# A change to a kernel

A Trainium2 kernel in Tile for eight cores. Each change is traced through the code before it is run; then its result is given, and at the end why.

## The inputs

From the reference program:

~~~python
D_MODEL = 1024
BATCH = 1
SEQ = 256
DEPTH = 1
MLA_HEADS = 8
MLA_Q_LORA = 384
MLA_KV_LORA = 256
MLA_DN = 64
MLA_DR = 32
MLA_DV = 64
ROPE_THETA = 10000.0
Q_BLOCK = 128
SSM_HEADS = 16
SSM_HEAD_DIM = 64
SSM_D_INNER = SSM_HEADS * SSM_HEAD_DIM
SSM_GROUPS = 4
SSM_STATE = 64
SSM_CONV = 5
SSM_CHUNK = 128
SSM_CONV_DIM = SSM_D_INNER + 2 * SSM_GROUPS * SSM_STATE
CNV_CH = 512
CNV_WIDTH = 31
N_EXPERTS = 32
TOP_K = 4
D_FF = 1024
SWIGLU_LIMIT = 7.0
SWIGLU_ALPHA = 1.702
MOE_BLOCK = 128
DN_ALPHA = (2 * DEPTH) ** 0.25
DN_BETA = (8 * DEPTH) ** -0.25
IN_SIZES = (MLA_Q_LORA, MLA_KV_LORA, MLA_DR,
            SSM_D_INNER, SSM_CONV_DIM, 2 * SSM_HEADS,
            CNV_CH, CNV_CH,
            3 * D_MODEL)
N_IN = sum(IN_SIZES)
kernel_name = "hybrid_mla_ssd_conformer_moe_deepnorm"
~~~

The reference program's inputs, by name, type and shape, before any split over the cores:

~~~text
x: bfloat16 [1, 256, 1024]
w_in: bfloat16 [1, 1024, 7360]
b_in: bfloat16 [1, 7360]
mla_q_norm: bfloat16 [1, 384]
mla_kv_norm: bfloat16 [1, 256]
mla_w_uq: bfloat16 [1, 384, 768]
mla_w_ukv: bfloat16 [1, 256, 1024]
w_br_attn: bfloat16 [1, 512, 1024]
ssm_conv_w: bfloat16 [1, 5, 1536]
ssm_conv_b: bfloat16 [1, 1536]
ssm_dt_bias: bfloat16 [1, 2, 16]
ssm_a_log: bfloat16 [1, 2, 16]
ssm_d: bfloat16 [1, 16]
ssm_norm: bfloat16 [1, 1024]
w_br_ssm: bfloat16 [1, 1024, 1024]
cnv_dw_w: bfloat16 [1, 31, 512]
cnv_dw_b: bfloat16 [1, 512]
cnv_ln_g: bfloat16 [1, 512]
cnv_ln_b: bfloat16 [1, 512]
w_br_conv: bfloat16 [1, 512, 1024]
b_br_conv: bfloat16 [1, 1024]
w_out: bfloat16 [1, 1024, 1024]
ln1_g: bfloat16 [1, 1024]
ln1_b: bfloat16 [1, 1024]
router_w: bfloat16 [1, 1024, 32]
router_b: bfloat16 [1, 32]
moe_w_gate_up: bfloat16 [1, 32, 1024, 2048]
moe_b_gate_up: bfloat16 [1, 32, 2048]
moe_w_down: bfloat16 [1, 32, 1024, 1024]
moe_b_down: bfloat16 [1, 32, 1024]
ln2_g: bfloat16 [1, 1024]
ln2_b: bfloat16 [1, 1024]
~~~

## The kernel

This version passes the check below. Parts that the changes do not touch are left out, as marked.

~~~python
import ml_dtypes
import numpy as np
import concourse.bass as bass
from concourse import mybir
BF = mybir.dt.bfloat16
F32 = mybir.dt.float32
H = mybir.dt.float16
I32 = mybir.dt.int32
ALU = mybir.AluOpType
ACT = mybir.ActivationFunctionType
AX = mybir.AxisListType
EIGHT = ("core_a", "core_b", "hbm")
GROUPS = [list(range(8))]
ALPHA = 2.0 ** 0.25
C = 96
def input_shard_spec():
    s = EIGHT
    return {
        "mla_q_norm": (None, s), "mla_kv_norm": (None, s),
        "mla_w_uq": (None, None, s), "mla_w_ukv": (None, None, s),
        "w_br_attn": (None, None, s), "w_br_ssm": (None, None, s), "w_br_conv": (None, None, s),
        "ssm_dt_bias": (None, None, s), "ssm_a_log": (None, None, s), "ssm_d": (None, s), "ssm_norm": (None, s),
        "cnv_dw_w": (None, None, s), "cnv_dw_b": (None, s), "cnv_ln_g": (None, s), "cnv_ln_b": (None, s),
        "b_br_conv": (None, s), "w_out": (None, None, s),
        "moe_w_gate_up": (None, s, None, None), "moe_b_gate_up": (None, s, None),
        "moe_w_down": (None, s, None, None), "moe_b_down": (None, s, None),
    }
# ... lines 28 to 38 left out
    pos = (np.arange(256)[:, None] * 10000.0 ** (-np.arange(0, 32, 2) / 32.0)[None, :]).astype(np.float32)
# ... lines 40 to 47 left out
def kernel(tc, ins, outs):
    nc = tc.nc
    v, sc, gp, pe, sy = nc.vector, nc.scalar, nc.gpsimd, nc.tensor, nc.sync
# ... lines 51 to 54 left out
    pid_v = v.partition_id()
    win = ins["w_in"][0].rearrange("(k p) n -> p k n", p=128)
    b_in = ins["b_in"]
    def mm(out, l, r, first, last):
        return pe.matmul(out, lhsT=l, rhs=r, start=first, stop=last)
    def gather(out, src):
        with tc.collective(replica_groups=GROUPS, shared_outs=[out[:]], sems=1) as cc:
            (r,) = cc.sems
            inc = cc.remote_dma_broadcast_einops(out[:], src[:], remote_sem=r, repeat="R p f -> S p R f")
            cc.wait_inc(r, inc, acquire=[out[:]])
    def payload(pool, n, name, tag=""):
        snd = pool.tile([128, n], I32, name=name + "s")
        rcv = pool.tile([128, 8, n], I32, name=name + "r", tag=tag or name + "r")
        return snd, rcv
    wp = tc.alloc_tile_pool(name="wp", bufs=2)
    cp = tc.alloc_tile_pool(name="cp", bufs=1)
    pp = tc.alloc_tile_pool(name="pp", bufs=8, space=bass.MemoryType.PSUM)
    psum = [pp]
    def ps(shape, dt=F32, name="ps", tag="ps"):
        return psum[-1].tile(shape, dt, name=name, tag=tag)
    def warm(n, l, r):
        o = ps([128, 512], name="warm")
        for _ in range(n):
            mm(o[:], l, r, True, True)
    wgu, wdn = {}, {}
    def expert_tiles(e, pool):
        wgu[e] = pool.tile([128, 8, 2048], BF, name=f"wgu{e}", tag="wgu")
        wdn[e] = pool.tile([128, 8, 1024], BF, name=f"wdn{e}", tag="wdn")
    stream = []
    def paced(dst, src):
        d = sy.dma_start(out=dst, in_=src)
        shape = dst.shape
        size, run = 2, 2 * shape[-1]
        for n in shape:
            size *= n
        cost = size / (330e3 if run >= 512 else 180e3)
        k, tot = len(stream) - 1, 0.0
        while k >= 0 and tot < 2.4:
            tot += stream[k][1]
            k -= 1
        if k >= 0:
            tc.add_manual_dep(d.ins, stream[k][0].ins.name,
                              mybir.DependencyInfo(mybir.DependencyClass.Sync, mybir.DependencyReason.DATA),
                              reason="load stream depth")
        stream.append((d, cost))
    def load_gu(e):
        src = ins["moe_w_gate_up"][0, e].rearrange("(k p) n -> p k n", p=128)
        for k in range(8):
            for n in range(2):
                paced(wgu[e][:, k, n * 1024:n * 1024 + 1024], src[:, k, n * 1024:n * 1024 + 1024])
                if later:
                    row(*later.pop(0), sy)
    def load_dn(e):
        src = ins["moe_w_down"][0, e].rearrange("(k p) n -> p k n", p=128)
        for k in range(8):
            paced(wdn[e][:, k, :], src[:, k, :])
    cb = cp.tile([128, 896], BF, name="cb")
    cf = cp.tile([128, 128], F32, name="cf")
    ident = cp.tile([128, 128], F32, name="ident")
    identb, triu, tril, triu_s = (cb[:, 128 * q:128 * q + 128] for q in range(4))
    iota = cb[:, 512:512 + C]
    negu, negl = cb[:, 640:768], cb[:, 768:896]
    onesb = cp.tile([128, 128], BF, name="onesb")
    half = cp.tile([128, 16], F32, name="half")
    lnb = cp.tile([128, 2, 128], F32, name="lnb")
    vrd = cp.tile([32, 128], BF, name="vrd")
    x1own = cp.tile([128, 2, 128], F32, name="x1own")
    g4w = cp.tile([128, 8, 204], I32, name="g4w")
    g4 = g4w[:].bitcast(BF)
    cst = cp.tile([128, 2, 32], F32, name="cst")
    gbc = cp.tile([128, 16], F32, name="gbc")
    bgc = cp.tile([128, 64], F32, name="bgc")
    bgr = cp.tile([64, 128], BF, name="bgr")
    bdn = cp.tile([4, 1024], BF, name="bdn")
    identh = cp.tile([128, 128], H, name="identh")
    pb = tc.alloc_tile_pool(name="pb", bufs=1, side="right")
    p1 = tc.alloc_tile_pool(name="p1", bufs=1)
    def T(shape, dt, name, tag=""):
        return p1.tile(shape, dt, name=name, tag=tag or name)
    def B(shape, dt, name, tag=""):
        return pb.tile(shape, dt, name=name, tag=tag or name)
    sc.preload_act_table_set("natural_log_exp_and_others")
    xsb = T([128, 2, 1024], BF, "xsb", tag="tga")
    xv = ins["x"][0].rearrange("(t p) d -> p t d", p=128)
    sy.dma_start(out=xsb[:, 0, :], in_=xv[:, 0, :])
    sc.dma_start(out=cb[:, 0:128], in_=cb_d[:, 0:128])
    sc.dma_start(out=xsb[:, 1, :], in_=xv[:, 1, :])
    wc = T([128, 8, 96], BF, "wc")
    paced(wc[:, :, 0:48], win[:, :, bass.ds(pid * 48, 48)])
    paced(wc[:, :, 64:96], win[:, :, bass.ds(pid * 32 + 384, 32)])
    vra = T([128, 128], BF, "vra")
    vrb = T([128, 128], BF, "vrb")
    vrc = B([128, 128], BF, "vrc")
    for q in (vra[:], vrb[:], vrc[:]):
        gp.memset(q, 0.0)
    grp_g = pid_g // 2
    grp = pid // 2
    def row(dst, src, eng=None):
        (eng or gp).dma_start(out=dst, in_=src)
    row(vra[0:1, 0:48], b_in[0:1, bass.ds(pid * 48, 48)], sy)
    row(vra[0:1, 64:96], b_in[0:1, bass.ds(pid * 32 + 384, 32)], sy)
    row(vra[1:2, 0:48], ins["mla_q_norm"][0:1, :])
    row(vra[1:2, 64:96], ins["mla_kv_norm"][0:1, :])
# ... lines 158 to 162 left out
    sc.dma_start(out=cb[:, 128:896], in_=cb_d[:, 128:896])
    wdk = T([128, 8, 64], BF, "wdk")
    paced(wdk[:, :, 0:32], win[:, :, 640:672])
    paced(wdk[:, :, 32:64], win[:, :, 3232:3264])
    wag = T([128, 8, 2, 64], BF, "wag")
    paced(wag[:, :, 1, :], win[:, :, bass.ds(pid * 64 + 3776, 64)])
# ... lines 169 to 186 left out
    wbc = T([128, 8, 128], BF, "wbc", tag="d")
    paced(wbc[:, :, 0:64], win[:, :, bass.ds(grp * 64 + 2720, 64)])
    paced(wbc[:, :, 64:128], win[:, :, bass.ds(grp * 64 + 2976, 64)])
    row(vrb[9:10, :], ins["ssm_norm"][0:1, :], sy)
    row(vrb[10:11, 64:128], ins["cnv_ln_g"][0:1, :], sy)
    row(vrb[11:12, 64:128], ins["cnv_ln_b"][0:1, :], sy)
    row(cf[:], cf_d[:], sy)
    wqk = T([128, 8, 224], BF, "wqk")
    v.memset(wqk[:], 0.0)
    paced(wqk[0:48, :, 0:96], ins["mla_w_uq"][0].rearrange("(r p) f -> p r f", p=48))
    paced(wqk[64:96, :, 96:224], ins["mla_w_ukv"][0].rearrange("(r p) f -> p r f", p=32))
    wz = T([128, 8, 128], BF, "wz", tag="e")
    paced(wz[:], win[:, :, bass.ds(pid * 128 + 672, 128)])
    row(vrc[0:3, :], b_in[0:1, 4288:7360].rearrange("o (r c) -> (o r) c", c=1024)[:, bass.ds(pid * 128, 128)], sy)
    row(vrc[3:4, :], ins["b_br_conv"][0:1, :], sy)
    wg = B([128, 8, 3, 128], BF, "wg", tag="f")
    for j in range(3):
        paced(wg[:, :, j, :], win[:, :, bass.ds(pid * 128 + 4288 + 1024 * j, 128)])
    wb = B([128, 8, 128], BF, "wb")
    paced(wb[0:64], ins["w_br_attn"][0].rearrange("(r p) f -> p r f", p=64))
    paced(wb[64:128], ins["w_br_conv"][0].rearrange("(r p) f -> p r f", p=64))
    wbs = B([128, 8, 128], BF, "wbs")
    paced(wbs[:], ins["w_br_ssm"][0].rearrange("(r p) f -> p r f", p=128))
    wo = B([128, 8, 128], BF, "wo")
    paced(wo[:], ins["w_out"][0].rearrange("(r p) f -> p r f", p=128))
    xown = B([128, 2, 128], BF, "xown")
    paced(xown[:], xv[:, :, bass.ds(pid * 128, 128)])
    rwv = ins["router_w"][0].rearrange("(r p) e -> p r e", p=128)
    rwb = B([128, 8, 32], BF, "rwb")
    paced(rwb[:], rwv)
    rwo = B([128, 32], BF, "rwo")
    paced(rwo[:], ins["router_w"][0][bass.ds(pid * 128, 128), :])
    later = [(vrc[4:5, :], ins["ln1_g"][0:1, bass.ds(pid * 128, 128)]),
             (vrc[5:6, :], ins["ln1_b"][0:1, bass.ds(pid * 128, 128)]),
             (vrc[8:9, 0:32], ins["router_b"][0:1, :]),
             (vrd[0:8, :], ins["ln1_g"][0].rearrange("(r p) -> r p", p=128)),
             (vrd[8:16, :], ins["ln1_b"][0].rearrange("(r p) -> r p", p=128)),
             (vrd[16:24, :], ins["ln2_g"][0].rearrange("(r p) -> r p", p=128)),
             (vrd[24:32, :], ins["ln2_b"][0].rearrange("(r p) -> r p", p=128)),
             (bgr[:], ins["moe_b_gate_up"][0].rearrange("e (c p) -> (e c) p", p=128)),
             (bdn[:], ins["moe_b_down"][0])]
    for e in range(2):
        expert_tiles(e, wp)
        load_gu(e)
        load_dn(e)
    def bcast(out, vr_, r, c0, n, first, last):
        return mm(out, identb[:, r:r + 1].to_broadcast([128, 128]), vr_[:, c0:c0 + n], first, last)
    def bcast_k(out, vr_, r):
        return mm(out, identb[0:32, r:r + 1].to_broadcast([32, 128]), vr_[:, :], True, True)
    def colbias(out, vr_, r, c0, m, n, first, last):
        return mm(out, vr_[:, c0:c0 + m], identb[:, r:r + 1].to_broadcast([128, n]), first, last)
    v.memset(onesb[:], 1.0)
    v.memset(half[:], -0.5)
    v.memset(wc[:, :, 48:64], 0.0)
    v.tensor_copy(out=identh[:], in_=identb)
    ii = T([128, 64], BF, "ii")
    v.tensor_copy(out=ii[0:64, :], in_=identb[0:64, 0:64])
    v.tensor_copy(out=ii[64:128, :], in_=identb[64:128, 64:128])
    order1 = tc.manual_schedule(engines={mybir.EngineType.PE})
    order1.__enter__()
    xT = T([128, 8, 256], BF, "xT")
    for h in range(2):
        px = ps([128, 4, 256], BF)
        for k in range(4):
            for t in range(2):
                kk = 4 * h + k
                pe.transpose(out=px[:, k, t * 128:(t + 1) * 128], in_=xsb[:, t, kk * 128:(kk + 1) * 128], identity=identb)
        if h == 0:
            v.tensor_copy(out=xT[:, 0:4, :], in_=px[:])
        else:
            sc.copy(out=xT[:, 4:8, :], in_=px[:])
    def proj(w, m=128, last=True):
        o = ps([128, 256])
        for k in range(8):
            mm(o[0:m, :], w(k), xT[:, k, :], k == 0, last and k == 7)
        return o
    pay0w, cew = payload(p1, 132, "pay0")
    pay0, ce = pay0w[:].bitcast(H), cew[:].bitcast(H)
    gp.memset(pay0w[96:128, 0:128], 0)
    csq = T([96, 256], BF, "csq")
    pc = proj(lambda k: wc[:, k, :], 96)
    pva = ps([128, 128], BF)
    pe.transpose(out=pva[:], in_=vra[:], identity=identb)
    va = T([128, 2], F32, "va")
    v.tensor_copy(out=va[:], in_=pva[:, 0:2])
    sc.activation(out=csq[:], in_=pc[0:96, :], func=ACT.Square, bias=va[0:96, 0:1])
    v.tensor_scalar(out=pay0[0:96, 0:256], in0=pc[0:96, :], scalar1=va[0:96, 0:1], scalar2=va[0:96, 1:2],
                    op0=ALU.add, op1=ALU.mult)
# ... lines 275 to 291 left out
    sc.activation(out=nA[:], in_=dtb[:, 4:8], func=ACT.Exp)
# ... lines 293 to 301 left out
    sc.activation(out=dneg[:], in_=dneg[:], func=ACT.Exp)
    sc.activation(out=dneg[:], in_=dneg[:], func=ACT.Ln, bias=1.0)
# ... lines 304 to 309 left out
    sc.activation(out=ldt[:], in_=dt[:], func=ACT.Ln)
    abc = T([128, 2, 4, 128], H, "abc")
    gp.tensor_copy(out=abc[:].rearrange("p a b c -> p (a b) c"),
                   in_=av[:].rearrange("p a b -> p (a b)").unsqueeze(2).to_broadcast([128, 8, 128]))
    def rstd(dst, src, mul, eps):
        n = dst.shape[1]
        v.tensor_scalar(out=dst, in0=src, scalar1=mul, scalar2=eps, op0=ALU.mult, op1=ALU.add)
        gp.tensor_tensor(out=dst, in0=dst, in1=half[:, 0:n], op=ALU.pow)
# ... lines 318 to 335 left out
    gp.tensor_scalar(out=vrh[:], in0=vrb[:], scalar1=0.5, scalar2=None, op0=ALU.mult)
    def pre_conv(w, brow, name):
        o = proj(w)
        u = T([128, 260], H, name)
        gp.memset(u[:, 0:2], 0.0)
        gp.memset(u[:, 258:260], 0.0)
        sc.activation(out=u[:, 2:258], in_=o[:], func=ACT.Identity, bias=vc[:, brow:brow + 1])
        return u
    uxs = pre_conv(lambda k: wxs[:, k, :], 1, "uxs")
    ubc = pre_conv(lambda k: wbc[:, k, :], 2, "ubc")
    th = p1.tile([128, 256], F32, name="th", tag="slt", bufs=2)
    sc.activation(out=th[:], in_=pg[:], func=ACT.Tanh, bias=vh[:, 4:5], scale=0.5)
# ... lines 348 to 352 left out
    gp.tensor_tensor(out=dg[:, 0:10, :], in0=identb.unsqueeze(1).to_broadcast([128, 10, 128]),
                     in1=vh[:, 13:23].unsqueeze(2).to_broadcast([128, 10, 128]), op=ALU.mult)
# ... lines 355 to 366 left out
    E = T([128, 2, 2, 384], F32, "E", tag="tga")
# ... lines 368 to 381 left out
        gp.tensor_tensor(out=dsl, in0=dsl, in1=E[:, :, st_, 256:384], op=ALU.add)
# ... lines 383 to 400 left out
    sinb = cf[:, 64:128].rearrange("p (t c) -> p t c", t=2)
    def rope(dst, src, name):
        ra = T([128, 2, 32], F32, "ra" + name)
        rb = T([128, 2, 32], F32, "rb" + name)
        v.tensor_tensor(out=ra[:], in0=src, in1=cosb, op=ALU.mult)
        v.tensor_tensor(out=rb[:, :, 0:16], in0=src[:, :, 16:32], in1=sinb[:, :, 0:16], op=ALU.mult)
        v.tensor_tensor(out=rb[:, :, 16:32], in0=src[:, :, 0:16], in1=sinb[:, :, 16:32], op=ALU.mult)
        v.tensor_tensor(out=dst, in0=ra[:], in1=rb[:], op=ALU.add)
# ... lines 409 to 416 left out
    gp.tensor_tensor(out=rrf, in0=rrf, in1=half[:, 0:4], op=ALU.pow)
# ... lines 418 to 423 left out
    sc.copy(out=qk[:, 0:2, 0:64], in_=pq[:, :, 0:64])
# ... lines 425 to 433 left out
    sc.activation(out=tbc[:], in_=pbc[:], func=ACT.Tanh)
# ... lines 435 to 440 left out
    txs = p1.tile([128, 256], F32, name="txs", tag="slt", bufs=2)
    sc.activation(out=txs[:], in_=pxs[:], func=ACT.Tanh)
# ... lines 443 to 461 left out
        sc.activation(out=pr[:, t, :], in_=psc[t][:], func=ACT.Exp, bias=nmx[:, tt], scale=rq[:, tt], accum_out=sm[:, tt])
# ... lines 463 to 465 left out
    M = T([128, 2, 2, 256], BF, "M", tag="c")
# ... lines 467 to 472 left out
    sc.copy(out=xst[:], in_=pxt[:])
    gt = B([128, 2, 3, 128], F32, "gt")
    def gates(t):
        pgt = ps([128, 384])
        for k in range(8):
            mm(pgt[:], xT[:, k, t * 128:(t + 1) * 128], wg[:, k, :, :].rearrange("p a b -> p (a b)"), k == 0, False)
        for j in range(3):
            bcast(pgt[:, 128 * j:128 * j + 128], vrc, j, 0, 128, False, j == 2)
        sc.activation(out=gt[:, t, :, :].rearrange("p a b -> p (a b)"), in_=pgt[:], func=ACT.Tanh, scale=0.5)
# ... lines 482 to 484 left out
        v.reciprocal(out=sm[:, tt], in_=sm[:, tt])
# ... lines 486 to 490 left out
    sc.copy(out=pT[:, 1, :], in_=ppt[:, 1, :])
# ... lines 492 to 494 left out
    tz = p1.tile([128, 256], F32, name="tz", tag="slt", bufs=2)
    sc.activation(out=tz[:], in_=pz[:], func=ACT.Tanh, scale=0.5)
# ... lines 497 to 507 left out
    sc.activation(out=ysq[:], in_=y1[:], func=ACT.Square)
# ... lines 509 to 516 left out
    sc.copy(out=pay1h[0:64, :], in_=pO[:])
# ... lines 518 to 529 left out
    ct = p1.tile([128, 256], F32, name="ct", tag="slt", bufs=2)
    ch = T([128, 256], F32, "ch")
    putv = put[hi].rearrange("p a b -> p (a b)")
    sc.activation(out=ct[hi], in_=putv, func=ACT.Tanh, scale=vh[hi, 10:11], bias=vh[hi, 11:12])
# ... lines 534 to 538 left out
    w3 = tc.alloc_tile_pool(name="w3", bufs=1, reuse_waits="tile")
# ... lines 540 to 577 left out
        sc.activation(out=ms1[:, g, :], in_=pS[1][:, g, :], func=ACT.Copy, scale=rs[:, 2 * g + 1:2 * g + 2])
# ... lines 579 to 581 left out
    gp.tensor_tensor(out=ms1[:, 0:2, :], in0=ms1[:, 0:2, :], in1=ms1[:, 2:4, :], op=ALU.add)
    gp.tensor_tensor(out=mS[:, 1, :], in0=ms1[:, 0, :], in1=ms1[:, 1, :], op=ALU.add)
# ... lines 584 to 599 left out
    sc.copy(out=lnb[:].rearrange("p a b -> p (a b)"), in_=plb[:, 0:256])
# ... lines 601 to 615 left out
    for q in range(2):
        for r in range(8):
            mm(pcs[:, q, :], gbb[:, 8 * q + r:8 * q + r + 1].to_broadcast([128, 128]), rwb[:, r, :], r == 0, q == 0 and r == 7)
    bcast(pcs[:, 1, :], vrc, 8, 0, 32, False, True)
    v.tensor_copy(out=cst[:], in_=pcs[:])
    pm = ps([128, 2, 128], name="pm")
    for t in range(2):
        for r in range(8):
            mm(pm[:, t, :], g2[:, r, t * 128:(t + 1) * 128], wo[:, r, :], r == 0, r == 7)
    rx = x1own
    v.scalar_tensor_tensor(out=rx[:], in0=xown[:], scalar=ALPHA, in1=pm[:], op0=ALU.mult, op1=ALU.add)
    pay4w = pb.tile([128, 204], I32, name="pay4w")
    pxo = ps([128, 256])
    for t in range(2):
        pe.transpose(out=pxo[:, t * 128:(t + 1) * 128], in_=rx[:, t, :], identity=ident[:])
    rT = B([128, 256], F32, "rT")
    sc.copy(out=rT[:], in_=pxo[:])
    gp.tensor_copy(out=pay4w[:, 0:128].bitcast(BF), in_=rx[:].rearrange("p a b -> p (a b)"))
    for t in range(2):
        v.bn_stats(out=pay4w[:, 192 + 6 * t:198 + 6 * t].bitcast(F32), in_=rx[:, t, :])
# ... lines 636 to 639 left out
    gather(g4w, pay4w)
    warm(8, g4[:, 0, 0:128], g4[:, 1:3, 0:256])
    order2.__exit__(None, None, None)
    order3 = tc.manual_schedule(engines={mybir.EngineType.PE, mybir.EngineType.DVE, mybir.EngineType.Activation})
    order3.__enter__()
    pb.release()
    expert_tiles(3, wp)
    load_gu(3)
    load_dn(3)
    p2 = tc.alloc_tile_pool(name="p2", bufs=1, side="right", reuse_waits="tile")
    T = lambda shape, dt, name, tag="": p2.tile(shape, dt, name=name, tag=tag or name)
    def stats(got, tag):
        m = T([128, 2, 2], F32, "lnm" + tag)
        for t in range(2):
            v.bn_aggr(out=m[:, t, :], in_=got[:, :, 6 * t:6 * t + 6])
        s_ = T([128, 2], F32, "lns" + tag)
        rstd(s_[:], m[:, :, 1], 1.0, 1e-5)
        return m, s_
    def affine(r, dst, gi):
        v.tensor_tensor(out=r[:], in0=r[:], in1=lnb[:, gi, :].unsqueeze(1).to_broadcast([128, 2, 128]), op=ALU.mult)
        v.tensor_tensor(out=dst[:], in0=r[:], in1=lnb[:, gi + 1, :].unsqueeze(1).to_broadcast([128, 2, 128]), op=ALU.add)
    mu, s1 = stats(g4w[:, :, 192:204].bitcast(F32), "1")
    nmu = T([128, 2, 2], F32, "nmu")
    v.tensor_scalar(out=nmu[:, 0, :], in0=mu[:, :, 0], scalar1=-1.0, scalar2=None, op0=ALU.mult)
    lg = T([128, 2, 32], F32, "lg")
    v.tensor_reduce(out=lg[:].rearrange("p a b -> p (a b)"), in_=g4w[:, :, 128:192].bitcast(F32).rearrange("p r c -> p c r"),
                    axis=AX.X, op=ALU.add)
    for t in range(2):
        v.scalar_tensor_tensor(out=lg[:, t, :], in0=cst[:, 0, :], scalar=nmu[:, 0, t:t + 1], in1=lg[:, t, :], op0=ALU.mult, op1=ALU.add)
        v.scalar_tensor_tensor(out=lg[:, t, :], in0=lg[:, t, :], scalar=s1[:, t:t + 1], in1=cst[:, 1, :], op0=ALU.mult, op1=ALU.add)
    v.tensor_tensor(out=nmu[:, 1, :], in0=nmu[:, 0, :], in1=s1[:], op=ALU.mult)
    x1n = T([128, 8, 2, 128], H, "x1n", tag="big0")
    for t in range(2):
        sc.activation(out=x1n[:, :, t, :], in_=g4[:, :, t * 128:(t + 1) * 128], func=ACT.Identity, scale=s1[:, t:t + 1], bias=nmu[:, 1, t:t + 1])
    m8 = T([128, 2, 8], F32, "m8")
    own = T([128, 2, 4], F32, "own")
    maskb = T([128, 2, 4], BF, "maskb")
    for t in range(2):
        v.max(out=m8[:, t, :], in_=lg[:, t, :])
    v.tensor_copy(out=own[:], in_=lg[:, :, bass.ds(pid_v * 4, 4)])
    v.tensor_tensor(out=maskb[:], in0=own[:], in1=m8[:, :, 3:4].to_broadcast([128, 2, 4]), op=ALU.is_ge)
    ppos = ps([128, 2, 4])
    mm(ppos[:, 0, :], triu_s, maskb[:, 0, :], True, True)
    mm(ppos[:, 1, :], onesb[:], maskb[:, 0, :], True, False)
    mm(ppos[:, 1, :], triu_s, maskb[:, 1, :], False, True)
    warm(3, g4[:, 0, 0:128], g4[:, 1:3, 0:256])
    pos = T([128, 2, 4], F32, "pos")
    v.scalar_tensor_tensor(out=pos[:], in0=ppos[:], scalar=1.0, in1=maskb[:], op0=ALU.add, op1=ALU.mult)
    hb = tc.alloc_tile_pool(name="hb", bufs=2, side="right")
    def gather_tokens(es, r):
        n = len(es)
        S = hb.tile([128, 2, n, C], H, name=f"S{n}", tag="S", bufs=1)
        xg = hb.tile([128, 8, n, C], H, name="xg", bufs=1) if r == 0 else T([128, 8, n, C], H, "xg1", tag="g5")
        for t in range(2):
            for i, e in enumerate(es):
                if r == 0:
                    v.tensor_scalar(out=S[:, t, i], in0=iota, scalar1=pos[:, t, e:e + 1], scalar2=None, op0=ALU.is_equal)
                else:
                    v.tensor_scalar(out=S[:, t, i], in0=iota, scalar1=float(r * C), scalar2=pos[:, t, e:e + 1], op0=ALU.add, op1=ALU.is_equal)
        for k in range(8):
            o = ps([128, n, C], name="oxg")
            for t in range(2):
                mm(o[:].rearrange("p a b -> p (a b)"), x1n[:, k, t, :], S[:, t].rearrange("p a b -> p (a b)"), t == 0, t == 1)
            if k % 2 == 0:
                v.tensor_scalar(out=xg[:, k], in0=o[:], scalar1=gbc[:, k:k + 1], scalar2=gbc[:, 8 + k:9 + k], op0=ALU.mult, op1=ALU.add)
            else:
                sc.activation(out=xg[:, k], in_=o[:], func=ACT.Identity, scale=gbc[:, k:k + 1], bias=gbc[:, 8 + k:9 + k])
        return S, [xg[:, :, i, :] for i in range(n)]
    def scatter_back(es, S):
        n = len(es)
        GT = []
        for i, e in enumerate(es):
            SG = hb.tile([128, 2, C], H, name="SG")
            for t in range(2):
                v.tensor_scalar(out=SG[:, t], in0=S[:, t, i], scalar1=G[:, t, e:e + 1], scalar2=None, op0=ALU.mult)
            g_ = hb.tile([C, 256], H, name=f"GT{n}", bufs=n)
            og = ps([C, 256], H, name="og")
            for t in range(2):
                pe.transpose(out=og[:, t * 128:(t + 1) * 128], in_=SG[:, t], identity=identh[:])
            v.tensor_copy(out=g_[:], in_=og[:])
            GT.append(g_)
        return GT
    def up(e, q, xg, wgu_, h_):
        pgu = [ps([128, 4, C], name="pgu") for _ in range(2)]
        for i in range(2):
            for j in range(4):
                c0 = 1024 * i + 128 * (4 * q + j)
                for k in range(8):
                    mm(pgu[i][:, j, :], wgu_[:, k, c0:c0 + 128], xg[:, k, :], k == 0, k == 7)
        g_ = hb.tile([128, 4, C], BF, name="g_")
        u_ = hb.tile([128, 4, C], BF, name="u_")
        t_ = hb.tile([128, 4, C], BF, name="t_")
        for j in range(4):
            c = 16 * e + 4 * q + j
            v.tensor_scalar(out=g_[:, j, :], in0=pgu[0][:, j, :], scalar1=bgc[:, c:c + 1], scalar2=7.0, op0=ALU.add, op1=ALU.min)
        sc.activation(out=t_[:], in_=g_[:], func=ACT.Tanh, scale=0.851)
        for j in range(4):
            c = 16 * e + 4 * q + j
            sc.activation(out=u_[:, j, :], in_=pgu[1][:, j, :], func=ACT.Identity, bias=bgc[:, c + 8:c + 9])
        v.tensor_scalar(out=u_[:], in0=u_[:], scalar1=7.0, scalar2=-7.0, op0=ALU.min, op1=ALU.max)
        v.scalar_tensor_tensor(out=u_[:], in0=u_[:], scalar=1.0, in1=g_[:], op0=ALU.add, op1=ALU.mult)
        v.scalar_tensor_tensor(out=h_[:, 4 * q:4 * q + 4, :], in0=t_[:], scalar=1.0, in1=u_[:], op0=ALU.add, op1=ALU.mult)
    def down(r, h_, wdn_):
        yb = hb.tile([C, 1024], BF, name="yb", tag=f"yb{r > 0}", bufs=1 if r else 3)
        py = [ps([C, 512], name="py") for _ in range(2)]
        for j in range(8):
            for n in range(2):
                mm(py[n][:], h_[:, j, :], wdn_[:, j, n * 512:(n + 1) * 512], j == 0, j == 7)
        v.tensor_copy(out=yb[:, 0:512], in_=py[0][:])
        sc.copy(out=yb[:, 512:1024], in_=py[1][:])
        return yb
    def hidden():
        return hb.tile([128, 8, C], BF, name="h_")
    S0, XG = gather_tokens(range(4), 0)
    nm0 = T([128, 2], F32, "nm0")
    se = T([128, 2], F32, "se")
    e4 = T([128, 2, 4], F32, "e4")
    G = T([128, 2, 4], F32, "G")
    Gb = T([128, 2, 4], BF, "Gb")
    v.tensor_scalar(out=nm0[:], in0=m8[:, :, 0], scalar1=-1.0, scalar2=None, op0=ALU.mult)
    for t in range(2):
        sc.activation(out=e4[:, t, :], in_=m8[:, t, 0:4], func=ACT.Exp, bias=nm0[:, t:t + 1], accum_out=se[:, t:t + 1])
        sc.activation(out=G[:, t, :], in_=own[:, t, :], func=ACT.Exp, bias=nm0[:, t:t + 1])
    pp.release()
    psum.append(tc.alloc_tile_pool(name="pp2", bufs=4, space=bass.MemoryType.PSUM, reuse_waits="tile"))
    hs = [hidden() for _ in range(2)]
    up(0, 0, XG[0], wgu[0], hs[0])
    up(0, 1, XG[0], wgu[0], hs[0])
    up(1, 0, XG[1], wgu[1], hs[1])
    ybs = [down(0, hs[0], wdn[0])]
    hs.append(hidden())
    v.reciprocal(out=se[:], in_=se[:])
    for t in range(2):
        v.scalar_tensor_tensor(out=G[:, t, :], in0=G[:, t, :], scalar=se[:, t:t + 1], in1=maskb[:, t, :], op0=ALU.mult, op1=ALU.mult)
    v.tensor_copy(out=Gb[:], in_=G[:])
    v.tensor_scalar(out=G[:], in0=G[:], scalar1=0.5, scalar2=None, op0=ALU.mult)
    up(1, 1, XG[1], wgu[1], hs[1])
    GTs0 = scatter_back(range(4), S0)
    up(2, 0, XG[2], wgu[2], hs[2])
    pct = ps([128, 4])
    for t in range(2):
        mm(pct[:], onesb[:], maskb[:, t, :], t == 0, t == 1)
    cmax = T([128, 1], F32, "cmax")
    v.tensor_reduce(out=cmax[:], in_=pct[:], axis=AX.X, op=ALU.max)
    cmi = T([128, 1], I32, "cmi")
    v.tensor_copy(out=cmi[:], in_=cmax[:])
    most = nc.values_load(cmi[0:1, 0:1], min_val=0, max_val=256)
    pg4 = ps([4, 256], BF)
    for t in range(2):
        pe.transpose(out=pg4[:, t * 128:(t + 1) * 128], in_=Gb[:, t, :], identity=identb)
    G4 = T([4, 256], BF, "G4")
    v.tensor_copy(out=G4[:], in_=pg4[:])
    ovf = T([128, 2, 1024], BF, "ovf", tag="big1")
    for t in range(2):
        for n in range(2):
            o = ps([128, 512], name="ob")
            mm(o[:], G4[:, t * 128:(t + 1) * 128], bdn[:, n * 512:(n + 1) * 512], True, True)
            if n == 0:
                v.tensor_copy(out=ovf[:, t, n * 512:(n + 1) * 512], in_=o[:])
            else:
                sc.copy(out=ovf[:, t, n * 512:(n + 1) * 512], in_=o[:])
    ybs.append(down(0, hs[1], wdn[1]))
    hs.append(hidden())
    for t in range(2):
        v.tensor_scalar(out=x1own[:, t, :], in0=x1own[:, t, :], scalar1=mu[:, t, 0:1], scalar2=s1[:, t:t + 1], op0=ALU.subtract, op1=ALU.mult)
    affine(x1own, x1own, 0)
    up(2, 1, XG[2], wgu[2], hs[2])
    gb2 = T([128, 2, 1024], H, "gb2")
    for q in range(2):
        for n in range(2):
            o = ps([128, 512], name="ogb")
            for r in range(4):
                bcast_k(o[:, 128 * r:128 * r + 128], vrd, 16 + 8 * q + 4 * n + r)
            v.tensor_copy(out=gb2[:, q, 512 * n:512 * n + 512], in_=o[:])
    with tc.If(most > C):
        expert_tiles(4, wp)
        for e in range(4):
            for k in range(8):
                sy.dma_start(out=wgu[4][:, k, :], in_=ins["moe_w_gate_up"][0, e, k * 128:(k + 1) * 128, :])
                sy.dma_start(out=wdn[4][:, k, :], in_=ins["moe_w_down"][0, e, k * 128:(k + 1) * 128, :])
            for r in range(1, -(-256 // C)):
                S1, (xg,) = gather_tokens([e], r)
                (GT,) = scatter_back([e], S1)
                h4 = hb.tile([128, 8, C], BF, name="h4", bufs=1)
                for q in range(2):
                    up(e, q, xg, wgu[4], h4)
                yb = down(r, h4, wdn[4])
                for t in range(2):
                    for n in range(2):
                        o = ps([128, 512], name="oo")
                        mm(o[:], GT[:, t * 128:(t + 1) * 128], yb[:, n * 512:(n + 1) * 512], True, True)
                        sl = ovf[:, t, n * 512:(n + 1) * 512]
                        v.tensor_tensor(out=sl, in0=sl, in1=o[:], op=ALU.add)
    oc = [[ps([128, 512], name="oc", tag="oc") for n in range(2)] for t in range(2)]
    def combine(e, first, last):
        for t in range(2):
            for n in range(2):
                if e < 0:
                    mm(oc[t][n][:], identb, ovf[:, t, n * 512:(n + 1) * 512], first, last)
                else:
                    mm(oc[t][n][:], GTs0[e][:, t * 128:(t + 1) * 128], ybs[e][:, n * 512:(n + 1) * 512], first, last)
    ybs.append(down(0, hs[2], wdn[2]))
    combine(-1, True, False)
    combine(0, False, False)
    for q in range(2):
        up(3, q, XG[3], wgu[3], hs[3])
    combine(1, False, False)
    combine(2, False, False)
    ybs.append(down(0, hs[3], wdn[3]))
    combine(3, False, True)
    pay5 = T([128, 8, 2, 128], BF, "pay5", tag="big0")
    for t in range(2):
        for n in range(2):
            dst = pay5[:, 4 * n:4 * n + 4, t, :]
            ov = oc[t][n][:].rearrange("p (a b) -> p a b", a=4)
            if n == 0:
                v.tensor_copy(out=dst, in_=ov)
            else:
                sc.copy(out=dst, in_=ov)
    warm(12, identb, gb2[:, 0, 0:512])
    order3.__exit__(None, None, None)
    g5 = T([128, 8, 256], BF, "g5")
    with tc.collective(replica_groups=GROUPS, shared_outs=[g5[:]], sems=1) as cc:
        (r_,) = cc.sems
        inc = cc.remote_dma_broadcast_einops(g5[:], pay5[:].rearrange("p a b c -> p a (b c)"), remote_sem=r_, rearrange="R P S F -> S P R F")
        cc.wait_inc(r_, inc, acquire=[g5[:]])
    pr5 = ps([128, 256], name="pr5")
    for r in range(8):
        mm(pr5[:], identb, g5[:, r, :], r == 0, r == 7)
    r2 = T([128, 2, 128], F32, "r2")
    v.scalar_tensor_tensor(out=r2[:], in0=x1own[:], scalar=ALPHA, in1=pr5[:].rearrange("p (a b) -> p a b", a=2), op0=ALU.mult, op1=ALU.add)
    payn = T([128, 2, 6], F32, "payn")
    payr = T([128, 2, 128], H, "payr")
    for t in range(2):
        v.bn_stats(out=payn[:, t, :], in_=r2[:, t, :])
    sc.copy(out=payr[:], in_=r2[:])
    gn = T([128, 8, 12], F32, "gn")
    of = T([128, 8, 2, 128], H, "of", tag="big1")
    with tc.collective(replica_groups=GROUPS, shared_outs=[gn[:], of[:]], sems=2) as cc:
        r1_, r2_ = cc.sems
        i1 = cc.remote_dma_broadcast_einops(gn[:], payn[:].rearrange("p a b -> p (a b)"), remote_sem=r1_, repeat="R p f -> S p R f")
# ... lines 881 to 892 left out
    sc.activation(out=zv[1], in_=of[:, :, 1, :], func=ACT.Identity, scale=s2[:, 1:2], bias=nm2[:, 1:2])
# ... lines 894 to 896 left out
        sy.dma_start(out=ov[t], in_=outb[:, t, :])
# ... lines 898 to 900 left out
~~~

## The check

Each version is built for the chip and then run in the instruction-level simulator with its race detector on. The run must end, and the outputs must be finite and agree with the reference within bounds. A version can fail by a data race, a semaphore race, a deadlock, NaN or inf, wrong values, a read of memory that it has not written, or a refusal by the build. The simulator fills memory that was never written with NaN and refuses most reads of bytes that still belong to an earlier tile. Tile gives a tile its slot at its first write; tiles of one tag take their slots in the order in which the code first writes them, while other ready work may be reordered; a deadlock over slots is found when the kernel is built.

## Change 1, to the kernel above

~~~diff
--- before.py
+++ after.py
@@ -117,7 +117,7 @@
     onesb = cp.tile([128, 128], BF, name="onesb")
     half = cp.tile([128, 16], F32, name="half")
     lnb = cp.tile([128, 2, 128], F32, name="lnb")
-    vrd = cp.tile([32, 128], BF, name="vrd")
+    vrd = cp.tile([16, 128], BF, name="vrd")
     x1own = cp.tile([128, 2, 128], F32, name="x1own")
     g4w = cp.tile([128, 8, 204], I32, name="g4w")
     g4 = g4w[:].bitcast(BF)
@@ -125,7 +125,7 @@
     gbc = cp.tile([128, 16], F32, name="gbc")
     bgc = cp.tile([128, 64], F32, name="bgc")
     bgr = cp.tile([64, 128], BF, name="bgr")
-    bdn = cp.tile([4, 1024], BF, name="bdn")
+    yb0 = cp.tile([C + 4, 1024], BF, name="yb0")
     identh = cp.tile([128, 128], H, name="identh")
     pb = tc.alloc_tile_pool(name="pb", bufs=1, side="right")
     p1 = tc.alloc_tile_pool(name="p1", bufs=1)
@@ -221,18 +221,14 @@
              (vrc[8:9, 0:32], ins["router_b"][0:1, :]),
              (vrd[0:8, :], ins["ln1_g"][0].rearrange("(r p) -> r p", p=128)),
              (vrd[8:16, :], ins["ln1_b"][0].rearrange("(r p) -> r p", p=128)),
-             (vrd[16:24, :], ins["ln2_g"][0].rearrange("(r p) -> r p", p=128)),
-             (vrd[24:32, :], ins["ln2_b"][0].rearrange("(r p) -> r p", p=128)),
              (bgr[:], ins["moe_b_gate_up"][0].rearrange("e (c p) -> (e c) p", p=128)),
-             (bdn[:], ins["moe_b_down"][0])]
+             (yb0[C:C + 4, :], ins["moe_b_down"][0])]
     for e in range(2):
         expert_tiles(e, wp)
         load_gu(e)
         load_dn(e)
     def bcast(out, vr_, r, c0, n, first, last):
         return mm(out, identb[:, r:r + 1].to_broadcast([128, 128]), vr_[:, c0:c0 + n], first, last)
-    def bcast_k(out, vr_, r):
-        return mm(out, identb[0:32, r:r + 1].to_broadcast([32, 128]), vr_[:, :], True, True)
     def colbias(out, vr_, r, c0, m, n, first, last):
         return mm(out, vr_[:, c0:c0 + m], identb[:, r:r + 1].to_broadcast([128, n]), first, last)
     v.memset(onesb[:], 1.0)
@@ -648,6 +644,9 @@
     load_dn(3)
     p2 = tc.alloc_tile_pool(name="p2", bufs=1, side="right", reuse_waits="tile")
     T = lambda shape, dt, name, tag="": p2.tile(shape, dt, name=name, tag=tag or name)
+    gb2 = T([128, 2, 1024], BF, "gb2")
+    for q, name in enumerate(("ln2_g", "ln2_b")):
+        paced(gb2[:, q, :], ins[name][0:1, :].to_broadcast([128, 1024]))
     def stats(got, tag):
         m = T([128, 2, 2], F32, "lnm" + tag)
         for t in range(2):
@@ -655,9 +654,6 @@
         s_ = T([128, 2], F32, "lns" + tag)
         rstd(s_[:], m[:, :, 1], 1.0, 1e-5)
         return m, s_
-    def affine(r, dst, gi):
-        v.tensor_tensor(out=r[:], in0=r[:], in1=lnb[:, gi, :].unsqueeze(1).to_broadcast([128, 2, 128]), op=ALU.mult)
-        v.tensor_tensor(out=dst[:], in0=r[:], in1=lnb[:, gi + 1, :].unsqueeze(1).to_broadcast([128, 2, 128]), op=ALU.add)
     mu, s1 = stats(g4w[:, :, 192:204].bitcast(F32), "1")
     nmu = T([128, 2, 2], F32, "nmu")
     v.tensor_scalar(out=nmu[:, 0, :], in0=mu[:, :, 0], scalar1=-1.0, scalar2=None, op0=ALU.mult)
@@ -666,36 +662,42 @@
                     axis=AX.X, op=ALU.add)
     for t in range(2):
         v.scalar_tensor_tensor(out=lg[:, t, :], in0=cst[:, 0, :], scalar=nmu[:, 0, t:t + 1], in1=lg[:, t, :], op0=ALU.mult, op1=ALU.add)
+    v.tensor_tensor(out=nmu[:, 1, :], in0=nmu[:, 0, :], in1=s1[:], op=ALU.mult)
+    for t in range(2):
         v.scalar_tensor_tensor(out=lg[:, t, :], in0=lg[:, t, :], scalar=s1[:, t:t + 1], in1=cst[:, 1, :], op0=ALU.mult, op1=ALU.add)
-    v.tensor_tensor(out=nmu[:, 1, :], in0=nmu[:, 0, :], in1=s1[:], op=ALU.mult)
     x1n = T([128, 8, 2, 128], H, "x1n", tag="big0")
-    for t in range(2):
-        sc.activation(out=x1n[:, :, t, :], in_=g4[:, :, t * 128:(t + 1) * 128], func=ACT.Identity, scale=s1[:, t:t + 1], bias=nmu[:, 1, t:t + 1])
+    sc.activation(out=x1n[:, :, 0, :], in_=g4[:, :, 0:128], func=ACT.Identity, scale=s1[:, 0:1], bias=nmu[:, 1, 0:1])
+    gp.tensor_scalar(out=x1n[:, :, 1, :], in0=g4[:, :, 128:256], scalar1=s1[:, 1:2], scalar2=nmu[:, 1, 1:2], op0=ALU.mult, op1=ALU.add)
     m8 = T([128, 2, 8], F32, "m8")
-    own = T([128, 2, 4], F32, "own")
     maskb = T([128, 2, 4], BF, "maskb")
+    own = lg[:, :, bass.ds(pid_v * 4, 4)]
     for t in range(2):
         v.max(out=m8[:, t, :], in_=lg[:, t, :])
-    v.tensor_copy(out=own[:], in_=lg[:, :, bass.ds(pid_v * 4, 4)])
-    v.tensor_tensor(out=maskb[:], in0=own[:], in1=m8[:, :, 3:4].to_broadcast([128, 2, 4]), op=ALU.is_ge)
+    v.tensor_tensor(out=maskb[:], in0=own, in1=m8[:, :, 3:4].to_broadcast([128, 2, 4]), op=ALU.is_ge)
     ppos = ps([128, 2, 4])
     mm(ppos[:, 0, :], triu_s, maskb[:, 0, :], True, True)
     mm(ppos[:, 1, :], onesb[:], maskb[:, 0, :], True, False)
     mm(ppos[:, 1, :], triu_s, maskb[:, 1, :], False, True)
+    pct = ps([128, 4])
+    for t in range(2):
+        mm(pct[:], onesb[:], maskb[:, t, :], t == 0, t == 1)
     warm(3, g4[:, 0, 0:128], g4[:, 1:3, 0:256])
     pos = T([128, 2, 4], F32, "pos")
     v.scalar_tensor_tensor(out=pos[:], in0=ppos[:], scalar=1.0, in1=maskb[:], op0=ALU.add, op1=ALU.mult)
     hb = tc.alloc_tile_pool(name="hb", bufs=2, side="right")
-    def gather_tokens(es, r):
-        n = len(es)
-        S = hb.tile([128, 2, n, C], H, name=f"S{n}", tag="S", bufs=1)
-        xg = hb.tile([128, 8, n, C], H, name="xg", bufs=1) if r == 0 else T([128, 8, n, C], H, "xg1", tag="g5")
+    def one_hot(es, r):
+        n, e = len(es), es[0]
+        S = hb.tile([128, 2, n, C], H, name=f"S{n}", tag=f"S{n}", bufs=2 if n > 1 else 1)
         for t in range(2):
-            for i, e in enumerate(es):
-                if r == 0:
-                    v.tensor_scalar(out=S[:, t, i], in0=iota, scalar1=pos[:, t, e:e + 1], scalar2=None, op0=ALU.is_equal)
-                else:
-                    v.tensor_scalar(out=S[:, t, i], in0=iota, scalar1=float(r * C), scalar2=pos[:, t, e:e + 1], op0=ALU.add, op1=ALU.is_equal)
+            if r == 0:
+                v.tensor_tensor(out=S[:, t], in0=iota.unsqueeze(1).to_broadcast([128, n, C]),
+                                in1=pos[:, t, e:e + n].unsqueeze(2).to_broadcast([128, n, C]), op=ALU.is_equal)
+            else:
+                v.tensor_scalar(out=S[:, t, 0], in0=iota, scalar1=float(r * C), scalar2=pos[:, t, e:e + 1], op0=ALU.add, op1=ALU.is_equal)
+        return S
+    def gather_tokens(S, r):
+        n = S.shape[2]
+        xg = hb.tile([128, 8, n, C], H, name="xg", bufs=2) if r == 0 else T([128, 8, n, C], H, "xg1", tag="g5")
         for k in range(8):
             o = ps([128, n, C], name="oxg")
             for t in range(2):
@@ -704,21 +706,23 @@
                 v.tensor_scalar(out=xg[:, k], in0=o[:], scalar1=gbc[:, k:k + 1], scalar2=gbc[:, 8 + k:9 + k], op0=ALU.mult, op1=ALU.add)
             else:
                 sc.activation(out=xg[:, k], in_=o[:], func=ACT.Identity, scale=gbc[:, k:k + 1], bias=gbc[:, 8 + k:9 + k])
-        return S, [xg[:, :, i, :] for i in range(n)]
-    def scatter_back(es, S):
-        n = len(es)
-        GT = []
-        for i, e in enumerate(es):
-            SG = hb.tile([128, 2, C], H, name="SG")
-            for t in range(2):
-                v.tensor_scalar(out=SG[:, t], in0=S[:, t, i], scalar1=G[:, t, e:e + 1], scalar2=None, op0=ALU.mult)
-            g_ = hb.tile([C, 256], H, name=f"GT{n}", bufs=n)
-            og = ps([C, 256], H, name="og")
-            for t in range(2):
-                pe.transpose(out=og[:, t * 128:(t + 1) * 128], in_=SG[:, t], identity=identh[:])
-            v.tensor_copy(out=g_[:], in_=og[:])
-            GT.append(g_)
-        return GT
+        return [xg[:, :, i, :] for i in range(n)]
+    def gated(e, S, i, bias=False):
+        n = C + 4 if bias else C
+        SG = hb.tile([128, 2, n], H, name=f"SG{n}", bufs=1 if bias else 3)
+        for t in range(2):
+            gp.tensor_scalar(out=SG[:, t, 0:C], in0=S[:, t, i], scalar1=Gh[:, t, e:e + 1], scalar2=None, op0=ALU.mult)
+        if bias:
+            gp.tensor_copy(out=SG[:, :, C:n], in_=G[:])
+        return SG
+    def turned(SG, r):
+        n = SG.shape[2]
+        g_ = hb.tile([n, 256], H, name=f"GT{n}{r > 0}", bufs=1 if r or n > C else 3)
+        og = ps([n, 256], H, name="og")
+        for t in range(2):
+            pe.transpose(out=og[:, t * 128:(t + 1) * 128], in_=SG[:, t], identity=identh[:])
+        sc.copy(out=g_[:], in_=og[:])
+        return g_
     def up(e, q, xg, wgu_, h_):
         pgu = [ps([128, 4, C], name="pgu") for _ in range(2)]
         for i in range(2):
@@ -739,97 +743,89 @@
         v.tensor_scalar(out=u_[:], in0=u_[:], scalar1=7.0, scalar2=-7.0, op0=ALU.min, op1=ALU.max)
         v.scalar_tensor_tensor(out=u_[:], in0=u_[:], scalar=1.0, in1=g_[:], op0=ALU.add, op1=ALU.mult)
         v.scalar_tensor_tensor(out=h_[:, 4 * q:4 * q + 4, :], in0=t_[:], scalar=1.0, in1=u_[:], op0=ALU.add, op1=ALU.mult)
-    def down(r, h_, wdn_):
-        yb = hb.tile([C, 1024], BF, name="yb", tag=f"yb{r > 0}", bufs=1 if r else 3)
+    def down(yb, h_, wdn_):
         py = [ps([C, 512], name="py") for _ in range(2)]
         for j in range(8):
             for n in range(2):
                 mm(py[n][:], h_[:, j, :], wdn_[:, j, n * 512:(n + 1) * 512], j == 0, j == 7)
-        v.tensor_copy(out=yb[:, 0:512], in_=py[0][:])
-        sc.copy(out=yb[:, 512:1024], in_=py[1][:])
+        v.tensor_copy(out=yb[0:C, 0:512], in_=py[0][:])
+        sc.copy(out=yb[0:C, 512:1024], in_=py[1][:])
         return yb
     def hidden():
         return hb.tile([128, 8, C], BF, name="h_")
-    S0, XG = gather_tokens(range(4), 0)
+    S01 = one_hot((0, 1), 0)
+    S23 = one_hot((2, 3), 0)
+    XG = gather_tokens(S01, 0)
     nm0 = T([128, 2], F32, "nm0")
     se = T([128, 2], F32, "se")
     e4 = T([128, 2, 4], F32, "e4")
+    ow = T([128, 2, 4], F32, "ow")
     G = T([128, 2, 4], F32, "G")
-    Gb = T([128, 2, 4], BF, "Gb")
-    v.tensor_scalar(out=nm0[:], in0=m8[:, :, 0], scalar1=-1.0, scalar2=None, op0=ALU.mult)
+    Gh = T([128, 2, 4], F32, "Gh")
+    ovf = T([128, 2, 1024], BF, "ovf", tag="big1")
+    gp.tensor_scalar(out=nm0[:], in0=m8[:, :, 0], scalar1=-1.0, scalar2=None, op0=ALU.mult)
+    gp.memset(ovf[:], 0.0)
+    v.tensor_copy(out=ow[:], in_=own)
     for t in range(2):
         sc.activation(out=e4[:, t, :], in_=m8[:, t, 0:4], func=ACT.Exp, bias=nm0[:, t:t + 1], accum_out=se[:, t:t + 1])
-        sc.activation(out=G[:, t, :], in_=own[:, t, :], func=ACT.Exp, bias=nm0[:, t:t + 1])
+        sc.activation(out=G[:, t, :], in_=ow[:, t, :], func=ACT.Exp, bias=nm0[:, t:t + 1])
+    cnt = T([128, 5], F32, "cnt")
+    v.tensor_copy(out=cnt[:, 0:4], in_=pct[:])
+    v.tensor_reduce(out=cnt[:, 4:5], in_=cnt[:, 0:4], axis=AX.X, op=ALU.max)
+    cmi = T([128, 5], I32, "cmi")
+    v.tensor_copy(out=cmi[:], in_=cnt[:])
     pp.release()
     psum.append(tc.alloc_tile_pool(name="pp2", bufs=4, space=bass.MemoryType.PSUM, reuse_waits="tile"))
     hs = [hidden() for _ in range(2)]
     up(0, 0, XG[0], wgu[0], hs[0])
+    XG += gather_tokens(S23, 0)
+    v.reciprocal(out=se[:], in_=se[:])
+    for t in range(2):
+        v.scalar_tensor_tensor(out=G[:, t, :], in0=G[:, t, :], scalar=se[:, t:t + 1], in1=maskb[:, t, :], op0=ALU.mult, op1=ALU.mult)
+    v.tensor_scalar(out=Gh[:], in0=G[:], scalar1=0.5, scalar2=None, op0=ALU.mult)
+    SGs = [gated(e, S01 if e < 2 else S23, e % 2, e == 0) for e in range(4)]
+    for t in range(2):
+        gp.tensor_scalar(out=x1own[:, t, :], in0=x1own[:, t, :], scalar1=mu[:, t, 0:1], scalar2=s1[:, t:t + 1], op0=ALU.subtract, op1=ALU.mult)
+    gp.tensor_tensor(out=x1own[:], in0=x1own[:], in1=lnb[:, 0, :].unsqueeze(1).to_broadcast([128, 2, 128]), op=ALU.mult)
+    gp.tensor_tensor(out=x1own[:], in0=x1own[:], in1=lnb[:, 1, :].unsqueeze(1).to_broadcast([128, 2, 128]), op=ALU.add)
     up(0, 1, XG[0], wgu[0], hs[0])
     up(1, 0, XG[1], wgu[1], hs[1])
-    ybs = [down(0, hs[0], wdn[0])]
+    ybs = [down(yb0, hs[0], wdn[0])]
     hs.append(hidden())
-    v.reciprocal(out=se[:], in_=se[:])
-    for t in range(2):
-        v.scalar_tensor_tensor(out=G[:, t, :], in0=G[:, t, :], scalar=se[:, t:t + 1], in1=maskb[:, t, :], op0=ALU.mult, op1=ALU.mult)
-    v.tensor_copy(out=Gb[:], in_=G[:])
-    v.tensor_scalar(out=G[:], in0=G[:], scalar1=0.5, scalar2=None, op0=ALU.mult)
     up(1, 1, XG[1], wgu[1], hs[1])
-    GTs0 = scatter_back(range(4), S0)
+    GTs = [turned(SGs[e], 0) for e in range(4)]
     up(2, 0, XG[2], wgu[2], hs[2])
-    pct = ps([128, 4])
-    for t in range(2):
-        mm(pct[:], onesb[:], maskb[:, t, :], t == 0, t == 1)
-    cmax = T([128, 1], F32, "cmax")
-    v.tensor_reduce(out=cmax[:], in_=pct[:], axis=AX.X, op=ALU.max)
-    cmi = T([128, 1], I32, "cmi")
-    v.tensor_copy(out=cmi[:], in_=cmax[:])
-    most = nc.values_load(cmi[0:1, 0:1], min_val=0, max_val=256)
-    pg4 = ps([4, 256], BF)
-    for t in range(2):
-        pe.transpose(out=pg4[:, t * 128:(t + 1) * 128], in_=Gb[:, t, :], identity=identb)
-    G4 = T([4, 256], BF, "G4")
-    v.tensor_copy(out=G4[:], in_=pg4[:])
-    ovf = T([128, 2, 1024], BF, "ovf", tag="big1")
-    for t in range(2):
-        for n in range(2):
-            o = ps([128, 512], name="ob")
-            mm(o[:], G4[:, t * 128:(t + 1) * 128], bdn[:, n * 512:(n + 1) * 512], True, True)
-            if n == 0:
-                v.tensor_copy(out=ovf[:, t, n * 512:(n + 1) * 512], in_=o[:])
-            else:
-                sc.copy(out=ovf[:, t, n * 512:(n + 1) * 512], in_=o[:])
-    ybs.append(down(0, hs[1], wdn[1]))
+    most = nc.values_load(cmi[0:1, 4:5], min_val=0, max_val=256)
+    def yb_tile(r=0):
+        return hb.tile([C, 1024], BF, name="yb", tag=f"yb{r > 0}", bufs=1 if r else 3)
+    ybs.append(down(yb_tile(), hs[1], wdn[1]))
     hs.append(hidden())
-    for t in range(2):
-        v.tensor_scalar(out=x1own[:, t, :], in0=x1own[:, t, :], scalar1=mu[:, t, 0:1], scalar2=s1[:, t:t + 1], op0=ALU.subtract, op1=ALU.mult)
-    affine(x1own, x1own, 0)
     up(2, 1, XG[2], wgu[2], hs[2])
-    gb2 = T([128, 2, 1024], H, "gb2")
-    for q in range(2):
-        for n in range(2):
-            o = ps([128, 512], name="ogb")
-            for r in range(4):
-                bcast_k(o[:, 128 * r:128 * r + 128], vrd, 16 + 8 * q + 4 * n + r)
-            v.tensor_copy(out=gb2[:, q, 512 * n:512 * n + 512], in_=o[:])
     with tc.If(most > C):
-        expert_tiles(4, wp)
-        for e in range(4):
-            for k in range(8):
-                sy.dma_start(out=wgu[4][:, k, :], in_=ins["moe_w_gate_up"][0, e, k * 128:(k + 1) * 128, :])
-                sy.dma_start(out=wdn[4][:, k, :], in_=ins["moe_w_down"][0, e, k * 128:(k + 1) * 128, :])
-            for r in range(1, -(-256 // C)):
-                S1, (xg,) = gather_tokens([e], r)
-                (GT,) = scatter_back([e], S1)
-                h4 = hb.tile([128, 8, C], BF, name="h4", bufs=1)
-                for q in range(2):
-                    up(e, q, xg, wgu[4], h4)
-                yb = down(r, h4, wdn[4])
-                for t in range(2):
-                    for n in range(2):
-                        o = ps([128, 512], name="oo")
-                        mm(o[:], GT[:, t * 128:(t + 1) * 128], yb[:, n * 512:(n + 1) * 512], True, True)
-                        sl = ovf[:, t, n * 512:(n + 1) * 512]
-                        v.tensor_tensor(out=sl, in0=sl, in1=o[:], op=ALU.add)
+        def overflow(e, r):
+            S1 = one_hot([e], r)
+            (xg,) = gather_tokens(S1, r)
+            GT = turned(gated(e, S1, 0), r)
+            h4 = hb.tile([128, 8, C], BF, name="h4", bufs=1)
+            for q in range(2):
+                up(e, q, xg, wgu[4 if e == 0 else e], h4)
+            yb = down(yb_tile(r), h4, wdn[4 if e == 0 else e])
+            for t in range(2):
+                for n in range(2):
+                    o = ps([128, 512], name="oo")
+                    mm(o[:], GT[:, t * 128:(t + 1) * 128], yb[:, n * 512:(n + 1) * 512], True, True)
+                    sl = ovf[:, t, n * 512:(n + 1) * 512]
+                    v.tensor_tensor(out=sl, in0=sl, in1=o[:], op=ALU.add)
+        for e in (1, 2, 3, 0):
+            more = nc.values_load(cmi[0:1, e:e + 1], min_val=0, max_val=256)
+            with tc.If(more > C):
+                if e == 0:
+                    expert_tiles(4, wp)
+                    for k in range(8):
+                        sy.dma_start(out=wgu[4][:, k, :], in_=ins["moe_w_gate_up"][0, e, k * 128:(k + 1) * 128, :])
+                        sy.dma_start(out=wdn[4][:, k, :], in_=ins["moe_w_down"][0, e, k * 128:(k + 1) * 128, :])
+                for r in range(1, -(-256 // C)):
+                    overflow(e, r)
     oc = [[ps([128, 512], name="oc", tag="oc") for n in range(2)] for t in range(2)]
     def combine(e, first, last):
         for t in range(2):
@@ -837,15 +833,15 @@
                 if e < 0:
                     mm(oc[t][n][:], identb, ovf[:, t, n * 512:(n + 1) * 512], first, last)
                 else:
-                    mm(oc[t][n][:], GTs0[e][:, t * 128:(t + 1) * 128], ybs[e][:, n * 512:(n + 1) * 512], first, last)
-    ybs.append(down(0, hs[2], wdn[2]))
+                    mm(oc[t][n][:], GTs[e][:, t * 128:(t + 1) * 128], ybs[e][:, n * 512:(n + 1) * 512], first, last)
     combine(-1, True, False)
     combine(0, False, False)
+    combine(1, False, False)
+    ybs.append(down(yb_tile(), hs[2], wdn[2]))
     for q in range(2):
         up(3, q, XG[3], wgu[3], hs[3])
-    combine(1, False, False)
     combine(2, False, False)
-    ybs.append(down(0, hs[3], wdn[3]))
+    ybs.append(down(yb_tile(), hs[3], wdn[3]))
     combine(3, False, True)
     pay5 = T([128, 8, 2, 128], BF, "pay5", tag="big0")
     for t in range(2):
~~~

### Trace

1. Diff in order.
 - `vrd` shrinks to 16 rows. `bdn` goes, and `yb0` [100,1024] BF comes.
 - `later` loses the two ln2 rows, and the down bias lands in `yb0[96:100]`. `bcast_k` is removed.
 - `gb2` becomes BF, filled by two paced broadcast DMAs. `affine` is removed.
 - The `nmu` order changes. Half of `x1n` moves to GpSimd. `own` becomes a register-offset view of `lg`. `pct` moves into pool `pp`.
 - `one_hot`, `gather_tokens`, `gated` and `turned` use tags S2, S1, xg, SG100, SG96, GT100False, GT96False and GT96True. `down` takes its output tile.
 - S01/S23, `ow`, `Gh`, `cnt` and a five-wide `cmi` are new. `ovf` is memset. The `x1own` affine moves to GpSimd. The G4 bias matmuls go.
 - Overflow becomes nested Ifs in the order 1, 2, 3, 0, reusing resident weights. Combine order changes.

2. `vrd` and removed names. Printed uses of rows 16 to 31 were only the `gb2` loop through `bcast_k`, and both go. `later` still writes rows 0:8 and 8:16. The lines that build `gbc` are left out, so whether they name `vrd` at 32 rows cannot be read; nothing printed needs more than 16. `affine` had one printed call, replaced by two GpSimd `tensor_tensor` steps.

3. `yb0`. Does every row exist before `combine(0)` reads all 100? Rows 96:100 come from `row(*later.pop(0), sy)` inside `load_gu(0)`: seven entries against 16 pops, so all are issued. The source is [4,1024], as `bdn` was. Rows 0:96 come from `down(yb0, ...)`, both column halves. The lhsT is `GTs[0]` [100,256], so K is 100 on both sides. All rows are written.

4. Bias arithmetic. `SG[:, :, C:n]` takes `G`, unhalved, shape [128,2,4] into [128,2,4]. Columns 0:96 take S times `Gh`, the half. The old code used unhalved `Gb` with `bdn` and halved G in SG, so scales match. `turned` transposes [128,100] into og [100,128] twice. Each run has 128 two-byte elements, an even count, so the paired transpose write of the Trainium skill's PSUM page lands each element in its place. `ovf` is zeroed, so `combine(-1)` adds nothing unless overflow ran.

5. `gb2` DMA. The source [1,1024] broadcasts to 128 rows; the Trainium skill's DMA page lets a source repeat, and no cast is needed because the same inputs formerly went by HWDGE into BF `vrd`. Can it block the sync queue in a cycle? It follows `load_dn(3)`, which waits for the `wdn` slot of expert 0, freed by `down(yb0, ...)`. That needs XG, hs and expert 0's weights, and the weights are loaded ahead on that queue. `gb2` is read only by `warm(12, ...)` and the tail. No cycle. Its later uses are in omitted lines; identb and gb2 are now both BF in the warm matmul.

6. Router reads. `nmu[:, 1]` needs `nmu[:, 0]` and s1, both earlier. `own` is read on VectorE only, by `maskb` and `ow`, matching `pid_v`; ScalarE reads `ow`. `ow` is written before the Exp calls. `lg` is not rewritten in between.

7. `x1n` half on GpSimd: `g4`, s1, nmu and x1n are all SBUF. Shapes are [128,8,128] both sides. The matmuls for t = 1 depend on that write through Tile. The other GpSimd operands (m8, S, Gh, G, x1own, lnb, mu) are SBUF too, so the no-PSUM rule holds.

8. `pct` in `pp`, 8 slots, under manual PE/DVE/ACT order. Its reader, the `cnt` copy, comes after all eight oxg evacuations. Could oxg wait for it? At oxg time, live slots are `pct` and unevacuated oxg tiles; `ppos` is freed by `pos`, earlier on VectorE, and warm has no reader. Slots come from a free pool, so seven remain for eight oxg tiles, and oxg0's evacuation precedes. Each oxg is 2·96·4 = 768 bytes, one bank. `pct` is read before `pp.release()`. No cycle.

9. `one_hot`. S01: iota broadcast [128,2,96] against pos[:, t, 0:2]; S23 uses 2:4. Both inputs are full 128-partition SBUF tiles starting in one quadrant. r = 1, 2 keeps the old scalar form, one expert. Values are small integers, so equality is exact. XG is extended to four before `XG[2]` is used.

10. Slots in `hb`. S2 two: S01, S23. xg two: both. SG100 one, SG96 three: experts 1, 2, 3. GT100False one, GT96False three. ybFalse three: experts 1, 2, 3, with `yb0` apart. h_ two: hs[2] is first written after `down(yb0, ...)`, hs[3] after the down of expert 2, and its slot is hs[1]'s, freed already. In overflow, SG96 reuses slots freed by `turned`, and GT96True, S1, h4, ybTrue rotate singly with every reader earlier in program order.

11. PSUM after the swap: `ps` four, `oc` four, eight banks. In up(0,0), two pgu tiles are evacuated before oxg of S23 needs more. Four og tiles are evacuated by ScalarE in order. Their inputs on GpSimd need G and S only. No cycle.

12. Overflow weights. `wp` has two slots: experts 0, 1, then 3 in 0's slot, 4 in 1's. Expert 1's overflow reads wgu[1] before expert 4 takes that slot, since the order is 1, 2, 3, 0. Does expert 3's data exist? Its loads precede the If and are waited on. wgu[2] belongs to an omitted allocation, and is still read by nothing later than `down` of expert 2. Bounds: cnt is at most 256, `cmi[0:1, e:e+1]` covers 0 to 3, and column 4 holds the maximum.

13. Space: S grows from 1536 to 1536+384; SG from 768 to 400+1152; G4 (512) goes; xg, GT, yb, gb2 stay. Growth is under 1 KiB and the total cannot be formed.

14. Weighing. No step ends in a fault. The riskiest access is expert 4's refill of expert 1's slot inside nested Ifs, closed by `for e in (1, 2, 3, 0)` with Tile's release tracking. Remaining doubt lies in the omitted `vrd` and `gb2` users and in the space left. The forecast is a pass.

Verdict before the run: it passes the check (chance of passing: 77 in 100).

### Result

The version deadlocked.

~~~text
concourse.bass_interp.DeadlockException: Deadlock detected!
Tile wgu4_3193 (needed by I-3192, BassTileConditionalBlock from kernel.py::821) is waiting for a slot of tag 'wgu' of pool 'wp' (bufs=2); all of that tag's slots are held by wgu1_236, wgu3_940.
If the tiles on a line above must be live at the same time, raise bufs= for their tag or give some of them another tag.
Core 0 deadlocked waiting for tile slot wgu4_3193 (space=SB, bytes=4194304, tag=Some("wgu_wp_101")) in instruction I-3192
~~~

## Trying a fix

The conditional block at line 821 is `with tc.If(more > C):`; its `expert_tiles(4, wp)`, reached for `e == 0`, asks for `wgu4_3193`. Tag `wgu` of `wp` has two slots, held by `wgu1_236` and `wgu3_940`. The change made `overflow` read `wgu[e]`, so both tiles are read inside the outer `tc.If(most > C)`. That If is one scheduling unit, and tiles from outside it stay held until it ends; `wgu[3]` is also read by the later `up(3, ...)`. The order 1, 2, 3, 0 frees nothing inside, so the outer block waits for itself. `wdn4` would meet the same wait. Expert 0 needs its own If after the outer one, where the tiles of expert 1 have no reader left. A third buffer would cost 4194304 bytes for `wgu` alone.

~~~diff
--- before.py
+++ after.py
@@ -817,14 +817,17 @@
                     sl = ovf[:, t, n * 512:(n + 1) * 512]
                     v.tensor_tensor(out=sl, in0=sl, in1=o[:], op=ALU.add)
-        for e in (1, 2, 3, 0):
+        for e in (1, 2, 3):
             more = nc.values_load(cmi[0:1, e:e + 1], min_val=0, max_val=256)
             with tc.If(more > C):
-                if e == 0:
-                    expert_tiles(4, wp)
-                    for k in range(8):
-                        sy.dma_start(out=wgu[4][:, k, :], in_=ins["moe_w_gate_up"][0, e, k * 128:(k + 1) * 128, :])
-                        sy.dma_start(out=wdn[4][:, k, :], in_=ins["moe_w_down"][0, e, k * 128:(k + 1) * 128, :])
                 for r in range(1, -(-256 // C)):
                     overflow(e, r)
+    more0 = nc.values_load(cmi[0:1, 0:1], min_val=0, max_val=256)
+    with tc.If(more0 > C):
+        expert_tiles(4, wp)
+        for k in range(8):
+            sy.dma_start(out=wgu[4][:, k, :], in_=ins["moe_w_gate_up"][0, 0, k * 128:(k + 1) * 128, :])
+            sy.dma_start(out=wdn[4][:, k, :], in_=ins["moe_w_down"][0, 0, k * 128:(k + 1) * 128, :])
+        for r in range(1, -(-256 // C)):
+            overflow(0, r)
     oc = [[ps([128, 512], name="oc", tag="oc") for n in range(2)] for t in range(2)]
     def combine(e, first, last):
~~~

After the first If, the weights of expert 1 have no reader, so `wgu4` and `wdn4` take their slots while expert 3 keeps the others. No tile or buffer is added, and the single-slot overflow tags are free again before the second If. New risks are one register value loaded outside an If and a second top-level block under the manual order. Values, races and the left-out tail are still untested, since the deadlock came first. A pass is likelier than not. Chance of passing: 77 in 100.

The patched version passed the check.

The run confirms that the slot deadlock is gone and that no further fault shows; the patched version was not run on a chip. The patch cures the fault with no added buffer. It gives up the shared guard for expert 0: its count is now loaded and tested even when `most` is at most `C`. "Expert 0 needs its own If" is too strong: loading expert 0 into `wgu[1]` and `wdn[1]` would request no slot at all.

## Why change 1 failed

A tile is released only after all its accessors, and Tile schedules a whole If as one unit. For a tile first written outside and read inside, the outer If is therefore the accessor, and no release can fall between its inner Ifs. The kernel before the change also called `expert_tiles(4, wp)` inside the If, but there the block read only `wgu[4]` and `wdn[4]`, so expert 1's tiles were finished before it.

On a chip. The build stops while the instructions are being ordered, so no program exists and nothing reaches a chip.

The trace in hindsight. Step 12 went wrong: "Expert 1's overflow reads wgu[1] before expert 4 takes that slot, since the order is 1, 2, 3, 0." It had the slots right (3 in expert 0's, 4 in expert 1's) but assumed that code order inside the block lets a slot change hands there. The printed lines showed otherwise: `wgu[4 if e == 0 else e]` and `expert_tiles(4, wp)` sit under the same outer `tc.If`, while the removed code read only index 4 there.

Step 14 repeats the claim by naming the loop order as the closing line. `wdn[1]` and `wdn[4]` have the same pattern with `bufs=2`. The message names only `wgu`, so a second cycle there is likely but not shown; the patched version moves both tiles out together.

Step 10 checked the rotating `hb` tags used in the block by program order too. No run shows a fault there, and the patched version keeps them: their tiles in the block are allocated inside it. The byte counts of step 13 recount correctly.

To carry over. When a change makes a Tile If block read resident tiles, check every tile of the same tag first written inside that block: with all slots held by tiles from outside the block that the block or later code reads, order within the block frees none of them.
